# A change to a kernel

A Trainium2 kernel in raw Bass. Each change is traced through the code before it is run; then its result is given, and at the end why.

## The inputs

From the reference program:

~~~python
D_MODEL = 1024
BATCH = 1
SEQ = 256
DEPTH = 2
N_A_LAYERS = DEPTH // 2
N_B_LAYERS = DEPTH - N_A_LAYERS
LRU_WIDTH = D_MODEL * 3 // 2
LRU_BLOCKS = 16
LRU_BLOCK_W = LRU_WIDTH // LRU_BLOCKS
CONV_WIDTH = 4
LRU_C = 8.0
N_Q_HEADS = 16
N_KV_HEADS = 2
GROUP = N_Q_HEADS // N_KV_HEADS
HEAD_DIM = 64
ATT_WIDTH = N_Q_HEADS * HEAD_DIM
WINDOW = 128
BLOCK = 128
EPS = 1e-6
DEPTH_2 = 1
N_HEADS_MOBA = 8
N_HEADS_SB = 8
D_MOBA = N_HEADS_MOBA * HEAD_DIM
D_SB = N_HEADS_SB * HEAD_DIM
MOBA_BLOCK = 256
MOBA_TOP_K = 3
Q_CHUNK = 128
ROPE_THETA = 500000.0
ROPE_DIM = HEAD_DIM // 4
D_FF = 2816
FFN_RES = 0.5
D_IN = 3 * D_MOBA + 3 * D_SB + 2 * D_MODEL
NEG = -1e30
_drawn_inputs = setup_inputs
def setup_inputs(seed=0):
    out = dict(first_inputs(seed))
    for name, value in second_inputs(seed + 1).items():
        if name != "x":
            out[name + "_2"] = value
    return out
def setup_inputs(seed=0):
    import zlib
    import numpy as np
    out = dict(_drawn_inputs(seed))
    spreads = {}
    factors = {'a_norm_g': 5.197,
     'a_gate_r_b': 8.0,
     'a_gate_i_b': 8.0,
     'kv_norm_g': 8.0,
     'k_norm_g': 8.0,
     'b_norm_g': 8.0,
     'q_norm_g': 8.0,
     'sinks': 41.343,
     'ffn1_norm_2': 21.744,
     'mix_norm_2': 21.824,
     'b_gate_2': 200.0,
     'ffn2_norm_2': 23.864}
    for name, (base, spread) in spreads.items():
        noise = np.random.default_rng([zlib.crc32(name.encode()), seed]).standard_normal(out[name].shape)
        drawn = base * np.exp(spread * noise) if base else spread * noise
        out[name] = __import__('jax').numpy.asarray(drawn.astype(out[name].dtype))
    for name, factor in factors.items():
        out[name] = (out[name] * factor).astype(out[name].dtype)
    return out
~~~

## The kernel

This version passes the check below. Parts that the changes do not touch are left out, as marked.

~~~python
from contextlib import ExitStack
import numpy as np
import concourse.bass as bass
from concourse import mybir
F32 = mybir.dt.float32
F32R = mybir.dt.float32r
I32 = mybir.dt.int32
ACT = mybir.ActivationFunctionType
ALU = mybir.AluOpType
AX = mybir.AxisListType
P = 128
T = 256
TB = T // P
D = 1024
KD = D // P
LRU = 1536
LT = LRU // P
# ... lines 18 to 21 left out
HD = 64
NQ = 16
NH = 8
DFF = 2816
FT = DFF // P
EPS = 1e-6
SCALE = HD ** -0.5
FFN_RES = 0.5
SLOPES = [float(np.float32(2.0 ** (-8.0 * (h + 1) / NQ))) for h in range(NQ)]
SC = T + P
# ... lines 32 to 38 left out
HALF = 4 * T
RING = 4
# ... lines 41 to 46 left out
H_RI = [8, 14, 16, 18]
def half_of(chunk):
    return 2 * chunk + 2 * sum(h <= 2 * chunk + 2 * g for g, h in enumerate(H_RI))
CONV_W, CONV_B, BR, BI, LAM = 0, 48, 60, 72, 84
ROWS_A = 96
# ... lines 52 to 54 left out
IDENT, TRI, DIST, CMASK, SBMASK, FREQ = 0, 128, 256, 512, 768, 1152
N_CONST = FREQ + ROT
# ... lines 57 to 61 left out
LAG = 4
# ... lines 63 to 65 left out
def fill(counts, first, r):
    return range(first + sum(counts[:r]), first + sum(counts[:r + 1]))
def swa_bank(s):
    return 0 if s == 2 else 4 + s % 2
# ... lines 70 to 75 stand in the diff
    return 7 if c == 2 else 4 + c % 2
def constants():
    c = np.zeros((P, N_CONST), np.float32)
    p = np.arange(P)[:, None]
    j = np.arange(P)[None, :]
    c[:, IDENT:IDENT + P] = p == j
# ... lines 82 to 91 left out
def build(nc, I, out):
    ctx = ExitStack()
    with ctx:
        def sb(name, shape, dt=F32):
            return ctx.enter_context(nc.sbuf_tensor(name, shape, dt))
        def sem(name):
            return ctx.enter_context(nc.semaphore(name))
        stage = sb("stage", [P, 2, 2, HALF])
        w_hi = sb("w_hi", [P, RING, HALF], F32R)
# ... lines 101 to 108 stand in the diff
        rows_b = sb("rows_b", [ROWS_B, P])
        par_n = sb("par_n", [P, KD])
        par_a = sb("par_a", [P, ROWS_A])
        par_b = sb("par_b", [P, ROWS_B])
        con = sb("con", [P, N_CONST])
        ones = sb("ones", [P, P])
        eps = sb("eps", [P, 1])
        pos = sb("pos", [P, TB], I32)
        angle = sb("angle", [P, 3, TB * ROT])
        sink = sb("sink", [P, NQ])
# ... lines 119 to 124 left out
        n_std = sb("n_std", [P, TB])
        n_rstd = sb("n_rstd", [P, TB])
        spread = sb("spread", [P, T])
        fin_gain = sb("fin_gain", [P, D])
        fin_ms, fin_ba = sb("fin_ms", [P, 4]), sb("fin_ba", [P, TB])
        head_sq = sb("head_sq", [P, 5 * 8])
        head_std = sb("head_std", [P, 5 * 8])
        head_inv = sb("head_inv", [P, 5 * 8])
# ... lines 133 to 141 stand in the diff
        SQ, XNF = 24, 32
        x_tok = tiles(12, 8).rearrange("p (b d) -> p b d", b=TB)
        x_rst = tiles(XNF, 8).rearrange("p (b d) -> p b d", b=TB)
        XB, GATE, RR, II, AA = 0, 12, 24, 36, 48
        gate_hi = tiles(AA, 14).rearrange("p (g w n) -> p g w n", g=2, w=2)
        x_in, con_in = [sem(f"x_in{tb}") for tb in range(TB)], sem("con_in")
        xs_a, xs_d, xt_done, w_first, w_first_hi, ms_part = (
            sem(n) for n in ("xs_a", "xs_d", "xt_done", "w_first", "w_first_hi", "ms_part"))
        rows_n_in, rows_a_in, rows_b_in = sem("rows_n_in"), sem("rows_a_in"), sem("rows_b_in")
        pos_in, sink_in, id_in = sem("pos_in"), sem("sink_in"), sem("id_in")
        stage_in = [sem(f"stage_in{q}") for q in range(4)]
        gate_in = [sem("gate_in0"), sem("gate_in1")]
        set_done = sem("set_done")
        hi_done, w_done, ring_free = sem("hi_done"), sem("w_done"), sem("ring_free")
# ... lines 156 to 161 stand in the diff
        ri_sig = sem("ri_sig")
# ... lines 163 to 178 stand in the diff
        m_raw, rope_a, rope_done = sem("m_raw"), sem("rope_a"), sem("rope_done")
        rope_turn, rope_out = sem("rope_turn"), sem("rope_out")
        z_done, z_sb, sb_abs, sb_exp, sb_ln, sp_done, c_done, d_done, w_exp = (
            sem(n) for n in ("z_done", "z_sb", "sb_abs", "sb_exp", "sb_ln", "sp_done", "c_done", "d_done", "w_exp"))
        ym_hi, ym_lo, g_sig = sem("ym_hi"), sem("ym_lo"), sem("g_sig")
        br_done, mg_a, mg_b, mg_f, mg_hi, mg_lo = (
            sem(n) for n in ("br_done", "mg_a", "mg_b", "mg_f", "mg_hi", "mg_lo"))
        fin_acc, fin_sq, fin_g, fin_bias, fin_std, fin_inv = (
            sem(n) for n in ("fin_acc", "fin_sq", "fin_g", "fin_bias", "fin_std", "fin_inv"))
        fin_gain_in, fin_a, fin_d, out_done = sem("fin_gain_in"), sem("fin_a"), sem("fin_d"), sem("out_done")
        def source(n):
            for g, h in enumerate(H_RI):
                if n in (h, h + 1):
                    return (gate_st, gate_hi)[g // 2][:, g % 2, n - h, :], gate_in[g // 2], 16 * 2 * len(GATE_PIECES)
            chunk = next(c for c in range(C_END) if half_of(c) == n - n % 2)
            return stage[:, chunk % 2, n % 2, :], stage_in[2 * (chunk % 2) + n % 2], 16 * (chunk // 2 + 1)
# ... lines 195 to 203 stand in the diff
        def stick_z(n):
            return flat[:, 48 * T + (n % 6) * SC:48 * T + (n % 6 + 1) * SC]
        def stick_sp(n):
            return flat[:, 24 * T + (n % 2) * SC:24 * T + (n % 2 + 1) * SC]
        def stick_ln(n):
            return flat[:, 27 * T + (n % 3) * SC:27 * T + (n % 3 + 1) * SC]
# ... lines 210 to 218 left out
        ident = con[:, IDENT:IDENT + P]
        GAINS = [par_n[:, :]] + [par_b[:, g:g + KD] for g in (KV_G, B_G, F1_G, MIX_G, F2_G, FIN_G)]
# ... lines 221 to 288 left out
        def _(pool):
# ... lines 290 to 329 left out
                i3 = tiles(II + 3 * g, 3)
                pool.tensor_tensor(i3, i3, tiles(RR + 3 * g, 3), ALU.mult).then_inc(lru_b, 1)
# ... lines 332 to 338 stand in the diff
                pool.wait_ge(sq_add, 3 * n - 1)
                plus(0, 4, 2)
                pool.wait_ge(sq_add, 3 * n)
                pool.tensor_tensor(tiles(SQ), tiles(SQ), tiles(SQ + 1), ALU.add).then_inc(sq_sum, 1)
# ... lines 343 to 356 stand in the diff
                    pool.tensor_scalar(dist_bias(r + 3), con[:, DIST:DIST + T], -SLOPES[r + 3], 1.0, ALU.mult, ALU.mult)\
                        .then_inc(bias_ready, 1)
# ... lines 359 to 361 left out
            pool.dma_start(fin_gain[:, :], I["final_norm_2"].rearrange("(o d) -> o d", o=1).to_broadcast([P, D]))\
# ... lines 363 to 368 left out
        def _(pe):
            SPLIT = ((w_hi, a_hi), (w_hi, a_lo), (w_lo, a_hi))
            def passes(dst, slot, c, k, start, stop):
                for n, (w, a) in enumerate(SPLIT):
                    mm = pe.matmul(dst, w[:, slot, c:c + P],
# ... lines 374 to 376 left out
            def by_token(dst, slot, c, n, k, tb, start, stop):
                for i, (w, a) in enumerate(SPLIT):
                    mm = pe.matmul(dst, a[:, k, tb * P:(tb + 1) * P], w[:, slot, c:c + n],
                                   start=start and i == 0, stop=stop and i == 2, skip_group_check=True)
                return mm
            def turn_ahead(k):
# ... lines 383 to 389 left out
                for tb in range(TB):
                    mm = pe.transpose(bank[5 + k % 3][:, tb * P:(tb + 1) * P], x_rst[:, tb, k * P:(k + 1) * P], ident)
                mm.then_inc(xt_done, 1)
            def col_half(chunk, h, b, first_tile=0, normed=None, ready=None, token=False):
                half = half_of(chunk) + h
                if chunk == C_X and h == 0:
                    pe.wait_ge(w_first, 1)
                else:
                    pe.wait_ge(w_done, half + 1 if ready is None else ready)
                for kk in range(4):
                    k = 4 * h + kk
                    if chunk == C_X:
                        if k == 2:
                            pe.wait_ge(w_done, 1)
                        if k < KD - 2:
                            turn_ahead(k + 2)
                    if normed is not None:
                        pe.wait_ge(xl_ready, KD * normed + k + 1)
                    if token:
                        for tb in range(TB):
                            mm = by_token(bank[b][:, tb * T:(tb + 1) * T], half % RING, kk * T, T,
                                          first_tile + k, tb, k == 0 and tb == 0, k == KD - 1)
                        continue
# ... lines 413 to 418 stand in the diff
                    col_half(chunk, h, b, **kw)
            def row_half(chunk, h, k, acc=(0, 1, 2, 3), first=False, last=None, ready=None, later=None):
                half = half_of(chunk) + h
                pe.wait_ge(w_done, half + 1 if ready is None else ready)
                for m in range(KD):
                    if later is not None and m == KD // 2:
                        pe.wait_ge(*later)
                    mm = passes(bank[acc[m // 2]][:, (m % 2) * T:(m % 2 + 1) * T], half % RING, m * P, k,
                                first and m % 2 == 0, last is not None)
                    if last is not None and m in (1, 3, 5):
                        mm.then_inc(last, 1)
                mm.then_inc(ring_free, 1)
            def token_bank(tb, h):
                return bank[2 * tb + h]
            def row_by_token(half, k, tb, h):
                slot, t, c = half % RING, slice(tb * P, (tb + 1) * P), slice(h * 512, (h + 1) * 512)
                for w, a in ((w_hi, a_lo), (w_lo, a_hi), (w_hi, a_hi)):
                    mm = pe.matmul(token_bank(tb, h)[:, :], a[:, k, t], w[:, slot, c], start=False, stop=w is w_hi and a is a_hi,
                                   skip_group_check=True)
                return mm
            def down_by_token(c_down, first):
# ... lines 440 to 444 left out
                for c in range(10):
                    pe.wait_ge(ff_lo, first + c + 1)
                    for r in range(2):
                        half = half_of(c_down + c) + r
# ... lines 449 to 470 left out
            def mean_squares(n, b):
                pe.wait_ge(sq_sum, n)
                for tb in range(TB):
                    mm = pe.matmul(bank[b][:, tb:tb + 1], tiles(SQ)[:, tb * P:(tb + 1) * P], ones[:, 0:1],
                                   start=True, stop=True)
                mm.then_inc(ms_ready, 1)
            def roots(n, b):
                pe.wait_ge(rstd_ready, n + 1)
                for tb in range(TB):
                    mm = pe.matmul(bank[b][:, tb * P:(tb + 1) * P], n_rstd[:, tb:tb + 1].to_broadcast([P, P]),
                                   ident, start=True, stop=True)
                mm.then_inc(rb_ready, 1)
# ... lines 483 to 490 left out
            for tb in range(TB):
                pe.wait_ge(x_in[tb], 16)
                for m in range(KD):
                    c = (m % 2) * T + tb * P
                    mm = pe.transpose(bank[m // 2][:, c:c + P], x_tok[:, tb, m * P:(m + 1) * P], ident)
# ... lines 496 to 500 left out
            def gates(g):
                banks = ((0, 1, 2), (3, 6, 7))[g % 2]
                for w in range(2):
                    half = H_RI[g] + w
                    pe.wait_ge(w_done, half + 1)
                    if w == 0:
                        pe.wait_ge(xbl, (3 * g + 2) // 2 + 1)
                        if g == 1:
                            pe.wait_ge(par_ready, 2)
# ... lines 510 to 512 left out
                    for k, m, c in GATE_TILES:
                        q = 3 * w + m
                        done[m] += 1
                        mm = passes(bank[banks[q // 2]][:, (q % 2) * T:(q % 2 + 1) * T], half % RING, c, 8 + 3 * g + k,
                                    done[m] == 1 and q % 2 == 0, done[m] == (2, 3, 2)[m])
                    mm.then_inc(ring_free, 1)
            for c in range(6):
                if c == 1:
                    pe.wait_ge(par_ready, 1)
                if c >= 2:
                    pe.wait_ge(conv_x, 2 * (c - 1))
# ... lines 524 to 533 stand in the diff
            pe.wait_ge(conv_x, LT)
            for c in range(6):
                if c == 2:
# ... lines 537 to 550 left out
            def head_turn(n):
# ... lines 552 to 555 left out
                for m in range(2):
                    for tb in range(TB):
                        mm = pe.transpose(bank[6 + n % 2][:, m * T + tb * P:m * T + (tb + 1) * P],
# ... lines 559 to 583 left out
            def scores_of_two(n, q, k, t):
                if n < NQ:
                    pe.wait_ge(hn_done, 2 + n // 4)
                if n >= 2:
                    pe.wait_ge(s_max, 2 * n)
                for c, w, keys in ((0, P, P), (P, T, T)):
                    for i in range(2):
                        r = slice(i * HD, (i + 1) * HD)
                        mm = pe.matmul(bank[i][:, c:c + w], q[r, t * T + c:t * T + c + P], k[r, 0:keys],
                                       start=True, stop=True)
                        if c:
                            mm.then_inc(s_done, 1)
            def turn(n):
                pe.wait_ge(p_norm, 2 * n + 2)
                if n >= 2:
# ... lines 599 to 605 stand in the diff
                for i in range(2):
                    pe.matmul(bank[o][i * HD:(i + 1) * HD, c:c + T], v[i][0], w[i][:, 0:T], start=True, stop=False,
                              skip_group_check=True)
                for i in range(2):
                    pe.matmul(bank[o][i * HD:(i + 1) * HD, c + P:c + T], v[i][1], w[i][:, T:SC], start=False, stop=True,
                              skip_group_check=True).then_inc(o_done, 1)
            def gated_out(c, h):
                if c == 0 and h == 0:
                    pe.wait_ge(s_max, 2 * NQ)
# ... lines 615 to 620 left out
            for r in range(NQ + LAG + 2):
# ... lines 622 to 625 left out
                if r >= LAG + 2 and (r - LAG) % 2:
# ... lines 627 to 630 left out
                    if n % 4 == 0 and n >= 8:
                        pe.wait_ge(o_out, n // 4 - 1)
# ... lines 633 to 639 left out
                if r > NQ:
                    gated_out(*divmod(r - NQ - 1, 2))
            for j in range(LAG + 1, 6):
                gated_out(*divmod(j, 2))
            pe.wait_ge(yb_lo, 4)
            row_tail(C_BO + 3, 14, acc=(0, 1, 4, 5), last=acc_done)
# ... lines 646 to 662 stand in the diff
                with pe.Fori(0, (FT // 2 - 3) // 2) as i:
                    pair(3, i)
                    pair(4, i)
                if n == 1:
                    down_by_token(c_down, first)
                    return
                for c in range(2):
                    pe.wait_ge(ff_lo, first + c + 1)
                    for h in range(2):
                        row_half(c_down + c, h, 8 + 2 * c + h, first=c == 0 and h == 0)
                base = half_of(c_down)
                with pe.Fori(0, 4) as i:
                    for c in range(2):
                        pe.wait_ge(ff_lo, i * 2 + (first + c + 3))
# ... lines 677 to 692 left out
            for j in range(12):
# ... lines 694 to 698 left out
                if j in MIX_TURN:
# ... lines 700 to 703 left out
                    for t in range(2):
                        for tb in range(TB):
                            mm = pe.transpose(bank[6][:, t * T + tb * P:t * T + (tb + 1) * P],
# ... lines 707 to 710 left out
            for r in range(NH + LAG + 2):
# ... lines 712 to 716 left out
                if r >= LAG + 2 and (r - LAG) % 2:
                    h = r - LAG - 3
                    pe.wait_ge(t_out, NQ + h + 2)
                    pe.wait_ge(m_val, 2)
                    values_of_two(NQ + h, 6 + h // 4,
                                  [[v[:, tb * 512 + i * HD:tb * 512 + (i + 1) * HD] for tb in range(TB)] for i in (h, h + 1)],
                                  [prob_t(NQ + h), prob_t(NQ + h + 1)])
                for j in fill(MOBA_FILL, 12, r):
                    mix_half(j)
            pe.wait_ge(m_raw, 8)
# ... lines 727 to 739 stand in the diff
                    pe.wait_ge(m_val, 4)
                if 2 <= r < NH + 2:
                    n = r - 2
# ... lines 743 to 778 left out
        def _(act):
            def f(out_, in_, func, **kw):
                return nc.scalar.activation(out_, in_, func, **kw)
            def hi(n, i=0, step=0):
                if n >= half_of(C_END):
                    return
                src, landed, count = source(n)
                act.wait_ge(landed, count + i * (16 * step // 4))
                if n >= RING:
                    act.wait_ge(ring_free, n - RING + 1 + i * step)
# ... lines 789 to 813 stand in the diff
            act.wait_ge(x_in[0], 16)
            f(tiles(SQ, 4), x_tok[:, 0, :], ACT.Square, accum_out=n_ms[:, 0:1]).then_inc(ms_ready, 1)
            act.wait_ge(x_in[1], 16)
            f(tiles(SQ + 4, 2), x_tok[:, 1, 0:2 * T], ACT.Square, accum_out=fin_ms[:, 0:1]).then_inc(ms_part, 1)
            act.wait_ge(set_done, 2)
            act.wait_ge(ms_ready, 2)
            f(n_std[:, :], n_ms[:, :], ACT.Sqrt, scale=1.0 / D, bias=eps[:, 0:1]).then_inc(std_ready, 1)
# ... lines 821 to 823 left out
            def normalised_hi(k):
                act.wait_ge(xt_done, k + 1)
                f(a_hi[:, k, :], bank[5 + k % 3][:, 0:T], ACT.Identity, scale=GAINS[0][:, k:k + 1]).then_inc(xh_ready, 1)
# ... lines 827 to 940 left out
            def tok_out(n):
# ... lines 942 to 945 left out
                for tb in range(TB):
                    y = f(by_tok(n)[:, tb * w:(tb + 1) * w], bank[swa_bank(n)][:, tb * T:tb * T + w], ACT.Identity,
                          scale=n_rstd[:, tb:tb + 1])
# ... lines 949 to 957 left out
            def head_out(n):
                act.wait_ge(hn_turn, n + 1)
                f(tiles(41, 2) if n == 0 else tiles(2 * n - 2, 2), bank[6 + n % 2][:, :], ACT.Identity,
                  scale=par_b[:, K_G:K_G + 1] if n == 0 else q_gain[:, 0:1]).then_inc(hn_done, 1)
            act.wait_ge(qg_ready, 1)
            def swa_slot(j):
# ... lines 964 to 973 left out
                for n in HEAD_TURN.get(j, ()):
                    head_out(n)
                hi(48 + j)
# ... lines 977 to 997 stand in the diff
            def gate_silu(c):
                act.wait_ge(q_raw, c + 1)
# ... lines 1000 to 1006 stand in the diff
                    turned(r - LAG)
                if r in SWA_HI:
                    swa_slot(SWA_HI[r])
                if r == NQ - 1:
                    act.preload_act_table(ACT.Silu)
                if r == NQ:
# ... lines 1013 to 1023 left out
            hi(68)
            hi(69)
            norm(2, half_of(C_F1), [(3, 0)])
# ... lines 1027 to 1044 stand in the diff
                      tiles(44 + 2 * (j % 2), 2), ACT.Copy).then_inc(ff_hi, 1)
                for j in range(3):
                    pair(j)
                with act.Fori(0, (FT // 2 - 3) // 2) as i:
                    pair(3, i)
                    pair(4, i)
                if n == 0:
                    act.wait_ge(trig_r, 1)
                    r, r_abs = (angle[:, i, :].rearrange("p (b n) -> p b n", b=TB) for i in (1, 2))
                    f(sine[:, :, 0:ROT], r, ACT.Sin, scale=-1.0).then_inc(trig_abs, 1)
# ... lines 1055 to 1068 left out
            def mix_values(c):
                act.wait_ge(ring_free, half_of(C_MIX) + 2 * c + 2)
                for tb in range(TB):
                    at = (16 if c < 6 else 20) * T + tb * 512 + (c % 2) * T
                    v = f(flat[:, at:at + T], bank[4 + c % 2][:, tb * T:(tb + 1) * T], ACT.Identity,
                          scale=n_rstd[:, tb:tb + 1])
                v.then_inc(m_val, 1)
            def branch_hi(b):
                act.wait_ge(o_done, NQ + 4 * b + 4)
                f(wide(a_hi[:, 8 + 2 * b:10 + 2 * b, :]), bank[6 + b % 2][:, :], ACT.Copy).then_inc(ym_hi, 1)
            H_M = half_of(C_MIX)
            def mix_slot(j):
                if j == 3:
                    root(3)
                if j in MIX_TURN:
                    n = MIX_TURN[j]
                    act.wait_ge(rope_turn, n + 1)
                    f(tiles(2 * n, 2), bank[6][:, :], ACT.Copy, scale=SCALE if n < 2 else 1.0).then_inc(rope_out, 1)
                hi(H_M + 4 + j)
                if j in (9, 11, 21, 23):
                    mix_values(j // 2)
            for j in range(12):
                mix_slot(j)
# ... lines 1092 to 1098 stand in the diff
                    for j in fill(MOBA_FILL, 12, r - 1):
                        mix_slot(j)
                if r == LAG + 6:
# ... lines 1102 to 1104 left out
            for r in range(NH + 5):
                if r < NH:
                    act.wait_ge(z_sb, r + 1)
# ... lines 1108 to 1111 left out
                    f(stick_ln(r), stick_ln(r), ACT.Exp, scale=-1.0).then_inc(sb_exp, 1)
# ... lines 1113 to 1168 left out
        def _(dve):
            def lo(n, i=0, step=0):
                if n >= half_of(C_END):
                    return
                src, landed, count = source(n)
                w = src.shape[-1]
                dve.wait_ge(hi_done, n + 1 + i * step)
                dve.tensor_tensor(w_lo[:, n % RING, 0:w], src, w_hi[:, n % RING, 0:w].bitcast(F32), ALU.subtract)\
                    .then_inc(w_done, 1)
# ... lines 1178 to 1184 left out
            def add(n, b, scale=1.0):
                if b == 3:
                    dve.wait_ge(ring_free, half_of(NEXT[n]))
                else:
                    dve.wait_ge(acc_done, 3 * n + b + 2)
                x, acc = wide(xres[:, 2 * b:2 * b + 2, :]), bank[(0, 1, 4, 5)[b] if n == 2 else b]
                dve.scalar_tensor_tensor(x, acc[:, :], scale, x, ALU.mult, ALU.add).then_inc(x_ready, 1)
            def residual(n, scale=1.0):
                for b in range(4):
                    add(n, b, scale)
            def root_inv(n):
# ... lines 1196 to 1202 stand in the diff
                lo(half)
                lo(half + 1)
                for b in range(5):
                    if b < 4:
                        add(n, b, scale)
# ... lines 1208 to 1216 left out
            def roots_out(n, b=3):
                dve.wait_ge(rb_ready, n)
                dve.tensor_copy(spread[:, :], bank[b][:, 0:T]).then_inc(rb_sb, 1)
                dve.wait_ge(rb_sb, n)
            def rooted(t, b, scale=1.0):
                y = tiles(t, 2).rearrange("p (t n) -> p t n", t=2)
                x = bank[b][:, :].rearrange("p (t n) -> p t n", t=2)
                by = spread[:, :].unsqueeze(1).to_broadcast([P, 2, T])
                if scale == 1.0:
                    return dve.tensor_tensor(y, x, by, ALU.mult)
                return dve.scalar_tensor_tensor(y, x, scale, by, ALU.mult, ALU.mult)
# ... lines 1228 to 1230 left out
            dve.tensor_tensor_reduce(tiles(SQ + 6, 2), x_tok[:, 1, 2 * T:D], x_tok[:, 1, 2 * T:D], 1.0, 0.0, ALU.mult, ALU.add,
                                     accum_out=fin_ms[:, 1:2]).then_inc(ms_part, 1)
# ... lines 1233 to 1255 left out
            dve.tensor_tensor(w_lo[:, 0, 2 * T:HALF], stage[:, 0, 0, 2 * T:HALF], w_hi[:, 0, 2 * T:HALF].bitcast(F32),
                              ALU.subtract).then_inc(w_done, 1)
# ... lines 1258 to 1260 left out
            for k in range(4, KD):
                normalised_lo(k)
# ... lines 1263 to 1269 stand in the diff
                low(8 + 2 * c, tiles(XB + 2 * c, 2), 2).then_inc(xbl, 1)
            e, den, z, z2, ser, big = (lam[:, j, :] for j in range(1, 7))
            def lam_after(step):
                dve.wait_ge(lam_step, step)
            def lam_ratio(n):
                if n == 9:
                    dve.wait_ge(lam_e, 2)
                    dve.tensor_scalar(den, e, 2.0, 1.0, ALU.add, ALU.mult).then_inc(lam_step, 1)
                    dve.tensor_scalar(big, par_a[:, LAM:LAM + LT], -1.0, 0.0, ALU.mult, ALU.max).then_inc(lam_step, 1)
                if n == 10:
                    lam_after(2)
                    dve.reciprocal(z, den).then_inc(lam_step, 1)
# ... lines 1282 to 1435 left out
                swa_slot(j)
            def masked_max(n, bias, floor):
# ... lines 1438 to 1459 stand in the diff
                dve.wait_ge(silu_b, c + 1)
                dve.wait_ge(o_out, c + 1)
# ... lines 1462 to 1466 left out
            def heads_out(b):
                dve.wait_ge(o_done, 4 * b + 4)
                dve.tensor_copy(tiles(16 + 2 * b, 2), bank[6 + b % 2][:, :]).then_inc(o_out, 1)
            for r in range(NQ + 2):
                if r < NQ:
# ... lines 1472 to 1478 stand in the diff
                    heads_out((r - 11) // 3)
            gated(0)
# ... lines 1481 to 1496 left out
            def angles():
# ... lines 1498 to 1509 left out
                step(dve.tensor_scalar(turns, t, -ROUND, 1.0, ALU.add, ALU.mult))
                for part in TURN_PARTS:
                    step(dve.scalar_tensor_tensor(r, turns, -part, r, ALU.mult, ALU.add))
                dve.tensor_scalar(r, r, -PI_LOW, PI_LOW, ALU.max, ALU.min).then_inc(trig_r, 1)
            def ffn(n, c_pair, c_down):
# ... lines 1515 to 1533 stand in the diff
                    if j:
                        lo(base + 4 * j + 3, i, 8)
                    dve.wait_ge(ff_hi, first + j + 1 + i * 2)
                    if j < 3:
                        low(8 + 2 * j, hid, 2).then_inc(ff_lo, 1)
                    else:
                        at = bass.ds(i * 4 + (8 + 2 * j), 2)
# ... lines 1541 to 1607 left out
            for j in range(12):
                mix_slot(j)
            for r in range(NH + 5):
# ... lines 1611 to 1617 stand in the diff
                if r == LAG + 6:
                    branch_lo(0)
            branch_lo(1)
            dve.wait_ge(o_done, NQ + NH)
            for r in range(NH + 5):
                if r < NH:
                    dve.wait_ge(z_done, r + 1)
                    if r >= 6:
                        dve.wait_ge(o_done, NQ + NH + r - 5)
                    dve.tensor_tensor(stick_z(r), bank[r % 2][:, 0:SC], con[:, SBMASK:SBMASK + SC], ALU.add)\
                        .then_inc(z_sb, 1)
# ... lines 1629 to 1740 left out
~~~

## The check

Each version is built for the chip and then run in the instruction-level simulator with its race detector on. The run must end, and the outputs must be finite and agree with the reference within bounds. A version can fail by a data race, a semaphore race, a deadlock, NaN or inf, wrong values, a read of memory that it has not written, or a refusal by the build. The simulator fills memory that was never written with NaN and refuses most reads of bytes that still belong to an earlier tile.

## Change 1, to the kernel above

~~~diff
--- before.py
+++ after.py
@@ -70,6 +70,10 @@
 MERGED = [(0, 1), (1, 1), (2, 2), (4, 2), (6, 2)]
 WARM = (8, 3)
 TOKEN_BANKS = [(0, 0), (0, 1), (1, 0), (1, 1)]
+def ffn_two(n, j, u):
+    return ((3, 1), (2, 0))[j][u] if n == 0 and j < 2 else 2 - 2 * (j % 2) + u
+def ffn_parts(n, j, u):
+    return n * FT + 2 * j + u + 1
 def gate_bank(c):
     return (4, 5, 7)[c % 3]
 def mix_bank(c):
@@ -101,8 +105,8 @@
         w_lo = sb("w_lo", [P, RING, HALF], F32R)
         gate_st = sb("gate_st", [P, 2, 2, GATE_COLS])
         xres = sb("xres", [P, KD, T])
-        a_hi = sb("a_hi", [P, 30, T], F32R)
-        a_lo = sb("a_lo", [P, 30, T], F32R)
+        acts = sb("acts", [P, 2, 30, T], F32R)
+        a_hi, a_lo = acts[:, 0, :, :], acts[:, 1, :, :]
         arena = sb("arena", [P, 62, T])
         rows_n = sb("rows_n", [KD, P])
         rows_a = sb("rows_a", [ROWS_A, P])
@@ -133,9 +137,9 @@
         top = sb("top", [P, 2 * (NQ + NH)])
         ntop = sb("ntop", [P, 2 * (NQ + NH)])
         rsum = sb("rsum", [P, 2 * (NQ + NH)])
-        esink = sb("esink", [P, 2 * (NQ + NH)])
         rden = sb("rden", [P, 2 * (NQ + NH)])
-        bank = [ctx.enter_context(nc.psum_tensor(f"bank{b}", [P, 512], F32)) for b in range(8)]
+        two = [ctx.enter_context(nc.psum_tensor(f"bank{2 * b}", [P, 2, 512], F32)) for b in range(4)]
+        bank = [two[b // 2][:, b % 2, :] for b in range(8)]
         def tiles(t, n=1):
             return arena[:, t:t + n, :].rearrange("p t n -> p (t n)")
         flat = arena[:, :, :].rearrange("p t n -> p (t n)")
@@ -156,6 +160,7 @@
         acc_done, x_ready, sq_ready, ms_ready = sem("acc_done"), sem("x_ready"), sem("sq_ready"), sem("ms_ready")
         std_ready, rstd_ready, rb_ready, rb_sb = sem("std_ready"), sem("rstd_ready"), sem("rb_ready"), sem("rb_sb")
         xn_ready, xh_ready, xl_ready = sem("xn_ready"), sem("xh_ready"), sem("xl_ready")
+        xh_second = sem("xh_second")
         par_t, par_ready, lam_e, lam_step, lam_ready = (
             sem(n) for n in ("par_t", "par_ready", "lam_e", "lam_step", "lam_ready"))
         conv_b, conv_s, conv_x, xbh, xbl = sem("conv_b"), sem("conv_s"), sem("conv_x"), sem("xbh"), sem("xbl")
@@ -163,16 +168,17 @@
         lru_a, lru_t, lru_aa, lru_m, lru_s, lru_bx, lru_b, lru_h, lru_silu = (
             sem(n) for n in ("lru_a", "lru_t", "lru_aa", "lru_m", "lru_s", "lru_bx", "lru_b", "lru_h", "lru_silu"))
         gate_raw, y_f, y_hi, y_lo = sem("gate_raw"), sem("y_f"), sem("y_hi"), sem("y_lo")
-        qg_ready = sem("qg_ready")
+        qg_ready, sink_col = sem("qg_ready"), sem("sink_col")
         hn_inv = sem("hn_inv")
         v_raw, tok_raw = sem("v_raw"), sem("tok_raw")
         sq_add, sq_sum = sem("sq_add"), sem("sq_sum")
         q_raw, hn_sq, hn_sum, hn_std, hn_tok, hn_turn, hn_done = (
             sem(n) for n in ("q_raw", "hn_sq", "hn_sum", "hn_std", "hn_tok", "hn_turn", "hn_done"))
-        bias_ready, s_done, s_max, s_neg, p_exp, den_sum, den_inv, p_norm, t_done, t_out, o_done, o_out = (
-            sem(n) for n in ("bias_ready", "s_done", "s_max", "s_neg", "p_exp", "den_sum", "den_inv", "p_norm",
+        bias_ready, s_done, s_max, s_neg, p_exp, den_inv, p_norm, t_done, t_out, o_done, o_out = (
+            sem(n) for n in ("bias_ready", "s_done", "s_max", "s_neg", "p_exp", "den_inv", "p_norm",
                              "t_done", "t_out", "o_done", "o_out"))
         ff_g, ff_u, m_val = sem("ff_g"), sem("ff_u"), sem("m_val")
+        ff_low, ff_add = sem("ff_low"), sem("ff_add")
         silu_b, yb_f, yb_hi, yb_lo = sem("silu_b"), sem("yb_f"), sem("yb_hi"), sem("yb_lo")
         ff_silu, ff_f, ff_hi, ff_lo = sem("ff_silu"), sem("ff_f"), sem("ff_hi"), sem("ff_lo")
         trig_s, trig_r, trig_abs, trig_ready = sem("trig_s"), sem("trig_r"), sem("trig_abs"), sem("trig_ready")
@@ -195,9 +201,13 @@
         def wide(t3):
             return t3.rearrange("p t n -> p (t n)")
         def score_buf(n):
-            return flat[:, 24 * T + n % (LAG + 1) * SC:24 * T + (n % (LAG + 1) + 1) * SC]
+            at = 24 * T + n % (LAG + 1) * (SC + 2)
+            return flat[:, at:at + SC + 2]
+        def score_parts(n, sinks):
+            s = score_buf(n)
+            return [s[:, 0:P + sinks], s[:, P + 1:SC + 1 + sinks]]
         def prob_t(n):
-            at = 24 * T + (LAG + 1 + n % 3) * SC
+            at = 59 * T if n % 3 == 2 else 24 * T + (LAG + 1) * (SC + 2) + n % 3 * SC
             return flat[:, at:at + SC]
         def dist_bias(n):
             return tiles(53 + n % 6)
@@ -332,7 +342,7 @@
             def square_sums(n):
                 def plus(a, b, w):
                     pool.tensor_tensor(tiles(SQ + a, w), tiles(SQ + a, w), tiles(SQ + b, w), ALU.add).then_inc(sq_add, 1)
-                pool.wait_ge(xl_ready, KD * (n + 1 + (n > 1)))
+                pool.wait_ge(xl_ready, KD * (n + 2))
                 pool.wait_ge(sq_ready, 4 * n)
                 plus(0, 2, 2)
                 plus(4, 6, 2)
@@ -343,14 +353,18 @@
             square_sums(1)
             def normalise(n):
                 pool.wait_ge(den_inv, n + 1)
+                for q, s in enumerate(score_parts(n, 0)):
+                    pool.tensor_scalar(s, s, rden[:, 2 * n + q:2 * n + q + 1], 1.0, ALU.mult, ALU.mult).then_inc(p_norm, 1)
+            def sinks_beside(n):
                 s = score_buf(n)
-                pool.tensor_scalar(s[:, 0:P], s[:, 0:P], rden[:, 2 * n:2 * n + 1], 1.0, ALU.mult, ALU.mult)\
-                    .then_inc(p_norm, 1)
-                pool.tensor_scalar(s[:, P:SC], s[:, P:SC], rden[:, 2 * n + 1:2 * n + 2], 1.0, ALU.mult, ALU.mult)\
-                    .then_inc(p_norm, 1)
+                pool.tensor_copy(s[:, P:P + 1], sink[:, n:n + 1])
+                pool.tensor_copy(s[:, SC + 1:SC + 2], sink[:, n:n + 1]).then_inc(sink_col, 1)
             pool.wait_ge(con_in, 16)
             pool.wait_ge(hn_done, 1)
+            pool.wait_ge(sink_in, 16)
             for r in range(-3, NQ + 2):
+                if 0 <= r + 2 < NQ:
+                    sinks_beside(r + 2)
                 if r + 3 < NQ:
                     if r >= 3:
                         pool.wait_ge(s_max, 2 * (r - 2))
@@ -413,6 +427,24 @@
                     for m in range(2):
                         mm = passes(bank[b][:, m * T:(m + 1) * T], half % RING, kk * T + m * P,
                                     first_tile + k, k == 0 and m == 0, k == KD - 1)
+                mm.then_inc(ring_free, 1)
+            def wide_half(chunk, h, p, normed=None, ready=None):
+                half = half_of(chunk) + h
+                pe.wait_ge(w_done, half + 1 if ready is None else ready)
+                for kk in range(4):
+                    k = 4 * h + kk
+                    if normed is not None:
+                        pe.wait_ge(xl_ready, KD * normed + k + 1)
+                    for m in range(2):
+                        c = kk * T + m * P
+                        if k == 0:
+                            pe.matmul(two[p][:, m, :], w_hi[:, half % RING, c:c + P], acts[:, :, k, :],
+                                      start=True, stop=False, skip_group_check=True)
+                        mm = pe.matmul(two[p][:, m, 0:T], w_lo[:, half % RING, c:c + P], a_hi[:, k, :],
+                                       start=False, stop=False, skip_group_check=True)
+                        if k:
+                            mm = pe.matmul(two[p][:, m, :], w_hi[:, half % RING, c:c + P], acts[:, :, k, :],
+                                           start=False, stop=k == KD - 1, skip_group_check=True)
                 mm.then_inc(ring_free, 1)
             def col_chunk(chunk, b, **kw):
                 for h in range(2):
@@ -524,10 +556,10 @@
                 col_chunk(C_X + c, 4 + c % 2, normed=0)
                 if c == 0:
                     pe.wait_ge(rows_a_in, 16 * 5)
-                    pe.wait_ge(x_ready, 4)
-                    pe.transpose(bank[3][:, 0:ROWS_A], rows_a[:, :], con[0:ROWS_A, IDENT:IDENT + ROWS_A])\
+                    pe.transpose(bank[7][:, 0:ROWS_A], rows_a[:, :], con[0:ROWS_A, IDENT:IDENT + ROWS_A])\
                         .then_inc(par_t, 1)
                 if c == 3:
+                    pe.wait_ge(x_ready, 4)
                     gates(0)
             for g in range(1, LG):
                 gates(g)
@@ -599,7 +631,8 @@
                     pe.wait_ge(t_out, n - 1)
                 p = score_buf(n)
                 for c in range(3):
-                    mm = pe.transpose(bank[2 + n % 2][:, c * P:(c + 1) * P], p[:, c * P:(c + 1) * P], ident)
+                    at = c * P + (c > 0)
+                    mm = pe.transpose(bank[2 + n % 2][:, c * P:(c + 1) * P], p[:, at:at + P], ident)
                 mm.then_inc(t_done, 1)
             def values_of_two(n, o, v, w):
                 c = (n // 2 % 2) * T
@@ -646,17 +679,20 @@
             def ffn(n, c_pair, c_down, normed):
                 first = n * (FT // 2)
                 def pair(j, i=0, normed=None):
+                    if j == 2:
+                        pe.wait_ge(rb_sb, 2 * n + 2)
                     if j >= 2:
-                        pe.wait_ge(ff_u, first + j - 1 + i * 2)
+                        pe.wait_ge(ff_add, ffn_parts(n, *((1, 0) if j == 2 else (j - 2, 1))) + i * 4)
                     for u in range(2):
                         for h in range(2):
                             half = half_of(c_pair) + 4 * j + 2 * u + h
-                            col_half(c_pair + u, h, 6 - 2 * (j % 2) + u, normed=normed if u == 0 else None,
-                                     ready=half + 1 + i * 8)
-                            if j == 0 and (u, h) == (1, 1):
-                                mean_squares(2 * n + 2, 2)
+                            wide_half(c_pair + u, h, ffn_two(n, j, u), normed=normed if u == 0 else None,
+                                      ready=half + 1 + i * 8)
                             if j == 1 and (u, h) == (0, 0):
-                                roots(2 * n + 2, 3)
+                                pe.wait_ge(ff_add, ffn_parts(n, 0, 0))
+                                mean_squares(2 * n + 2, 6 - 2 * n)
+                            if j == 1 and (u, h) == (0, 1):
+                                roots(2 * n + 2, 7 - 2 * n)
                 pair(0, normed=normed)
                 pair(1)
                 pair(2)
@@ -727,13 +763,16 @@
             pe.wait_ge(s_max, 2 * (NQ + NH))
             v = tiles(20, 4)
             for r in range(NH + 5):
-                if r < NH:
+                if r < NH and r % 2 == 0:
                     if r >= 2:
-                        pe.wait_ge(z_sb, r - 1)
-                    q, k, z = tiles(8 + r // 2), tiles(12 + r // 2), bank[r % 2]
-                    s = slice((r % 2) * HD, (r % 2 + 1) * HD)
-                    pe.matmul(z[:, 0:T], k[s, 0:P], q[s, 0:T], start=True, stop=True)
-                    pe.matmul(z[:, T:SC], k[s, P:T], q[s, P:T], start=True, stop=True).then_inc(z_done, 1)
+                        pe.wait_ge(z_sb, r)
+                    q, k = tiles(8 + r // 2), tiles(12 + r // 2)
+                    for i in range(2):
+                        s = slice(i * HD, (i + 1) * HD)
+                        pe.matmul(bank[i][:, 0:T], k[s, 0:P], q[s, 0:T], start=True, stop=True)
+                    for i in range(2):
+                        s = slice(i * HD, (i + 1) * HD)
+                        pe.matmul(bank[i][:, T:SC], k[s, P:T], q[s, P:T], start=True, stop=True).then_inc(z_done, 1)
                 if r == 2:
                     pe.wait_ge(t_out, NQ + NH)
                 if r == 5:
@@ -789,25 +828,35 @@
                 f(w_hi[:, n % RING, 0:src.shape[-1]], src, ACT.Copy).then_inc(hi_done, 1)
             def root(n):
                 act.wait_ge(ms_ready, TB + n)
-                f(n_std[:, :], bank[2][:, 0:TB], ACT.Sqrt, scale=1.0 / D, bias=eps[:, 0:1])\
+                f(n_std[:, :], bank[{2: 6, 4: 4}.get(n, 2)][:, 0:TB], ACT.Sqrt, scale=1.0 / D, bias=eps[:, 0:1])\
                     .then_inc(std_ready, 1)
             def gained_hi(s, dst, k):
-                f(a_hi[:, dst + k, :], xres[:, k, :], ACT.Identity, scale=GAINS[s][:, k:k + 1]).then_inc(xh_ready, 1)
+                f(a_hi[:, dst + k, :], xres[:, k, :], ACT.Identity, scale=GAINS[s][:, k:k + 1])\
+                    .then_inc(xh_second if s == 2 else xh_ready, 1)
             def norm(n, half, sets):
                 act.preload_act_table(ACT.Sqrt)
                 for h in range(2):
                     hi(half + h)
+                def squares(b):
+                    f(tiles(SQ + 2 * b, 2), wide(xres[:, 2 * b:2 * b + 2, :]), ACT.Square).then_inc(sq_ready, 1)
                 for b in range(4):
                     act.wait_ge(x_ready, 4 * n + b + 1)
                     for k in (2 * b, 2 * b + 1):
                         gained_hi(*sets[0], k)
                     if b == 3:
                         hi(half + 2)
-                    f(tiles(SQ + 2 * b, 2), wide(xres[:, 2 * b:2 * b + 2, :]), ACT.Square).then_inc(sq_ready, 1)
+                    if len(sets) == 1:
+                        squares(b)
+                    elif b:
+                        for k in (2 * b - 2, 2 * b - 1):
+                            gained_hi(*sets[1], k)
+                if len(sets) > 1:
+                    gained_hi(*sets[1], KD - 2)
+                    gained_hi(*sets[1], KD - 1)
                 hi(half + 3)
-                for s, dst in sets[1:]:
-                    for k in range(KD):
-                        gained_hi(s, dst, k)
+                if len(sets) > 1:
+                    for b in range(4):
+                        squares(b)
             act.preload_act_table(ACT.Sqrt)
             act.dma_start(ident, I["constants"][:, IDENT:IDENT + P]).then_inc(id_in, 16)
             act.dma_start(rows_n[:, :], I["a_norm_g"].rearrange("o (k p) -> (o k) p", p=P)).then_inc(rows_n_in, 16)
@@ -977,21 +1026,19 @@
             for j in range(min(SWA_HI.values())):
                 swa_slot(j)
             act.preload_act_table(ACT.Exp)
-            def softmax_exp(n, sinks=None):
+            def softmax_exp(n, sinks):
                 act.wait_ge(s_neg, n + 1)
-                s = score_buf(n)
-                e = f(s[:, 0:P], s[:, 0:P], ACT.Exp, bias=ntop[:, 2 * n:2 * n + 1], accum_out=rsum[:, 2 * n:2 * n + 1])
-                e = f(s[:, P:SC], s[:, P:SC], ACT.Exp, bias=ntop[:, 2 * n + 1:2 * n + 2],
-                      accum_out=rsum[:, 2 * n + 1:2 * n + 2])
-                if sinks is not None:
-                    e = f(esink[:, 2 * n:2 * n + 2], ntop[:, 2 * n:2 * n + 2], ACT.Exp, bias=sinks)
+                if sinks:
+                    act.wait_ge(sink_col, n + 1)
+                for q, s in enumerate(score_parts(n, sinks)):
+                    at = slice(2 * n + q, 2 * n + q + 1)
+                    e = f(s, s, ACT.Exp, bias=ntop[:, at], accum_out=rsum[:, at])
                 e.then_inc(p_exp, 1)
             def turned(n):
                 act.wait_ge(t_done, n + 1)
                 if n >= 3:
                     act.wait_ge(o_done, n - 2)
                 f(prob_t(n), bank[2 + n % 2][:, 0:SC], ACT.Copy).then_inc(t_out, 1)
-            act.wait_ge(sink_in, 16)
             def out_hi(c):
                 act.wait_ge(yb_f, c + 1)
                 f(wide(a_hi[:, 8 + 2 * c:10 + 2 * c, :]), tiles(16 + 2 * c, 2), ACT.Copy).then_inc(yb_hi, 1)
@@ -1000,7 +1047,7 @@
                 f(tiles(8 + 2 * c, 2), tiles(8 + 2 * c, 2), ACT.Silu).then_inc(silu_b, 1)
             for r in range(NQ + LAG):
                 if r < NQ:
-                    softmax_exp(r, sink[:, r:r + 1])
+                    softmax_exp(r, 1)
                 if r == NQ:
                     gate_silu(0)
                 if r >= LAG:
@@ -1027,18 +1074,25 @@
             def ffn(n, c_pair, c_down):
                 first, base = n * (FT // 2), half_of(c_pair) + 4
                 def pair(j, i=0):
+                    def low_part(u):
+                        act.wait_ge(ring_free, base + 4 * j - 2 + 2 * u + i * 8)
+                        f(tiles((40, 36)[u] + 2 * (j % 2), 2).rearrange("p (t n) -> p t n", t=2),
+                          two[ffn_two(n, j, u)][:, :, T:2 * T], ACT.Copy).then_inc(ff_low, 1)
                     hi(base + 4 * j, i, 8)
+                    low_part(0)
                     hi(base + 4 * j + 1, i, 8)
                     if j == 0:
                         hi(base + 2)
+                        low_part(1)
+                        hi(base + 3)
                         root(2 * n + 2)
                         act.preload_act_table(ACT.Silu)
-                        hi(base + 3)
                     act.wait_ge(ff_g, first + j + 1 + i * 2)
                     gate = tiles(40 + 2 * (j % 2), 2)
                     f(gate, gate, ACT.Silu).then_inc(ff_silu, 1)
                     if j:
                         hi(base + 4 * j + 2, i, 8)
+                        low_part(1)
                         hi(base + 4 * j + 3, i, 8)
                     act.wait_ge(ff_f, first + j + 1 + i * 2)
                     f(wide(a_hi[:, bass.ds(i * 4 + (8 + 2 * j), 2), :]) if j >= 3 else wide(a_hi[:, 8 + 2 * j:10 + 2 * j, :]),
@@ -1092,7 +1146,7 @@
             act.preload_act_table(ACT.Exp)
             for r in range(NH + 5):
                 if r < NH:
-                    softmax_exp(NQ + r)
+                    softmax_exp(NQ + r, 0)
                 if LAG <= r < NH + LAG:
                     turned(NQ + r - LAG)
                 if r >= 1:
@@ -1196,7 +1250,10 @@
                 dve.wait_ge(std_ready, n + 1)
                 dve.reciprocal(n_rstd[:, :], n_std[:, :]).then_inc(rstd_ready, 1)
             def gained_lo(s, dst, k):
-                dve.wait_ge(xh_ready, KD * s + k + 1)
+                if s == 2:
+                    dve.wait_ge(xh_second, k + 1)
+                else:
+                    dve.wait_ge(xh_ready, KD * (s - (s > 2)) + k + 1)
                 dve.scalar_tensor_tensor(a_lo[:, dst + k, :], xres[:, k, :], GAINS[s][:, k:k + 1],
                                          a_hi[:, dst + k, :].bitcast(F32), ALU.mult, ALU.subtract).then_inc(xl_ready, 1)
             def norm(n, scale, half, sets):
@@ -1263,7 +1320,7 @@
             lo(2)
             lo(3)
             dve.wait_ge(par_t, 2)
-            dve.tensor_copy(par_a[:, :], bank[3][:, 0:ROWS_A]).then_inc(par_ready, 1)
+            dve.tensor_copy(par_a[:, :], bank[7][:, 0:ROWS_A]).then_inc(par_ready, 1)
             dve.wait_ge(par_ready, 2)
             def xb_lo(c):
                 dve.wait_ge(xbh, c + 1)
@@ -1438,22 +1495,17 @@
                 dve.wait_ge(s_done, n + 1)
                 if n > LAG:
                     dve.wait_ge(t_done, n - LAG)
-                s, ps = score_buf(n), bank[n % 2]
+                ps = bank[n % 2]
                 for q, (c, w) in enumerate(((0, P), (P, T))):
-                    dve.tensor_tensor_reduce(s[:, c:c + w], ps[:, c:c + w], bias[:, T - w:T], 1.0, floor, ALU.add, ALU.max,
+                    dve.tensor_tensor_reduce(score_parts(n, 0)[q], ps[:, c:c + w], bias[:, T - w:T], 1.0, floor, ALU.add, ALU.max,
                                              accum_out=top[:, 2 * n + q:2 * n + q + 1]).then_inc(s_max, 1)
                 dve.wait_ge(s_max, 2 * n + 2)
                 dve.tensor_scalar(ntop[:, 2 * n:2 * n + 2], top[:, 2 * n:2 * n + 2], -1.0, 1.0, ALU.mult, ALU.mult)\
                     .then_inc(s_neg, 1)
-            def inverse_sum(n, sinks):
+            def inverse_sum(n):
                 dve.wait_ge(p_exp, n + 1)
                 c = slice(2 * n, 2 * n + 2)
-                total = rsum
-                if sinks:
-                    dve.tensor_tensor(esink[:, c], esink[:, c], rsum[:, c], ALU.add).then_inc(den_sum, 1)
-                    dve.wait_ge(den_sum, n + 1)
-                    total = esink
-                dve.reciprocal(rden[:, c], total[:, c]).then_inc(den_inv, 1)
+                dve.reciprocal(rden[:, c], rsum[:, c]).then_inc(den_inv, 1)
             dve.wait_ge(sink_in, 16)
             dve.wait_ge(con_in, 16)
             def gated(c):
@@ -1472,7 +1524,7 @@
                     dve.wait_ge(bias_ready, r + 1)
                     masked_max(r, dist_bias(r), sink[:, r:r + 1])
                 if r >= 2:
-                    inverse_sum(r - 2, True)
+                    inverse_sum(r - 2)
                 if r in SWA_LO:
                     swa_slot(SWA_LO[r])
                 if r in (11, 14):
@@ -1515,19 +1567,33 @@
                 first, base = n * (FT // 2), half_of(c_pair) + 4
                 def pair(j, i=0):
                     gate, up, hid = (tiles(t + 2 * (j % 2), 2) for t in (40, 36, 44))
+                    def both_parts(u):
+                        dve.wait_ge(ff_low, ffn_parts(n, j, u) + i * 4)
+                        y = (gate, up)[u].rearrange("p (t n) -> p t n", t=2)
+                        dve.tensor_tensor(y, y, two[ffn_two(n, j, u)][:, :, 0:T], ALU.add).then_inc(ff_add, 1)
+                    def rooted_sum(u, scale=1.0):
+                        dve.wait_ge(ff_add, ffn_parts(n, j, u) + i * 4)
+                        y = (gate, up)[u].rearrange("p (t n) -> p t n", t=2)
+                        by = spread[:, :].unsqueeze(1).to_broadcast([P, 2, T])
+                        if scale == 1.0:
+                            return dve.tensor_tensor(y, y, by, ALU.mult)
+                        return dve.scalar_tensor_tensor(y, y, scale, by, ALU.mult, ALU.mult)
                     lo(base + 4 * j, i, 8)
+                    both_parts(0)
+                    if j:
+                        rooted_sum(0).then_inc(ff_g, 1)
                     lo(base + 4 * j + 1, i, 8)
                     if j == 0:
                         lo(base + 2)
+                        both_parts(1)
+                        lo(base + 3)
                         root_inv(2 * n + 2)
-                        lo(base + 3)
-                        roots_out(2 * n + 2)
-                    dve.wait_ge(ring_free, base + 4 * j - 2 + i * 8)
-                    rooted(40 + 2 * (j % 2), 6 - 2 * (j % 2)).then_inc(ff_g, 1)
+                        roots_out(2 * n + 2, 7 - 2 * n)
+                        rooted_sum(0).then_inc(ff_g, 1)
                     if j:
                         lo(base + 4 * j + 2, i, 8)
-                    dve.wait_ge(ring_free, base + 4 * j + i * 8)
-                    rooted(36 + 2 * (j % 2), 7 - 2 * (j % 2), FFN_RES if n == 1 else 1.0).then_inc(ff_u, 1)
+                        both_parts(1)
+                    rooted_sum(1, FFN_RES if n == 1 else 1.0).then_inc(ff_u, 1)
                     dve.wait_ge(ff_silu, first + j + 1 + i * 2)
                     dve.wait_ge(ff_u, first + j + 1 + i * 2)
                     dve.tensor_tensor(hid, gate, up, ALU.mult).then_inc(ff_f, 1)
@@ -1611,7 +1677,7 @@
                 if r < NH:
                     masked_max(NQ + r, con[:, CMASK:CMASK + T], -3e38)
                 if 2 <= r < NH + 2:
-                    inverse_sum(NQ + r - 2, False)
+                    inverse_sum(NQ + r - 2)
                 if r >= 1:
                     for j in fill(MOBA_FILL, 12, r - 1):
                         mix_slot(j)
~~~

### Trace

1. The hunks in order.
- `ffn_two`, `ffn_parts`: PSUM pair and count per FFN chunk.
- `acts` holds `a_hi`/`a_lo`; `two` holds bank pairs; `esink` goes.
- New semaphores `xh_second`, `sink_col`, `ff_low`, `ff_add`; `den_sum` goes.
- Score buffers widen to 386 columns; every third `prob_t` moves to 59*T.
- Pool: `square_sums` count, `sinks_beside`, `normalise`.
- PE: `wide_half`; `rows_a` transpose to bank 7; shifted `turn`; FFN waits; stick scores by twos.
- ACT: `root` bank, `norm` order, `softmax_exp`, `low_part`.
- DVE: `gained_lo`, `par_a` source, `masked_max`, `inverse_sum`, FFN `both_parts`/`rooted_sum`.

2. `wide_half`: is each operand legal? `acts[:, :, k, :]` is 2 x 256 = 512 moving columns with an outer step of 7680 elements; the output `two[p][:, m, :]` is 512 fp32, one 2 KiB bank. The Trainium skill's PSUM page limits a matmul output to one bank, and this meets it. At k=0 the wide product has `start=True` and sets bits over all 512 columns; `w_lo` x `a_hi` then adds to columns 0:256. For k=1..7 both add. m=0 and m=1 are separate banks, so neither start clears the other's bits. The sum of columns 0:256 and 256:512 is the former three products.

3. Counts. With H = `half_of(c_pair)`, `low_part` waits `base + 4 * j - 2 + 2 * u`, which is H+2 and H+4 at j=0, H+6 and H+8 at j=1, and 8 more per loop trip. Those are the ends of the matching halves. ACT issues u=0, u=1 for every j, so `ff_low` reaches `n * FT + 2 * j + u + 1` exactly; DVE's `ff_add` likewise. Eleven pairs give 22 = `FT`.

4. Bank reuse, n=0. Pairs use j=0: 3,1; j=1: 2,0; j=2: 2,3; j=3: 0,1. At j=2 PE waits `ff_add` 3, covering (0,0) and (1,0), and `rb_sb` 2, covering banks 6 and 7 used for the norm. At j=3 it waits 4, covering (0,1) and (1,1). At j=4 it waits 6. In loop trip i=1, `pair(3,1)` is j=5 and waits 8, which is (3,1). For n=1, j=0: 2,3; j=1: 0,1; j=2 waits 25, covering 23 and 24. These orders hold.

5. Do `mean_squares` and `roots` meet a reader? PE waits `ffn_parts(n, 0, 0)` first. n=0 then writes bank 6 and bank 7, both in `two[3]`, whose pair (0,0) has been added; n=1 uses 4 and 5 in `two[2]`, likewise. `root` maps 2 to 6 and 4 to 4, and `roots_out` gets 7 and 5. They agree.

6. Do the down-projections into banks 0 to 3 overwrite pair 9, which now sits in `two[0]`, `two[1]`? Pair 10 waits only for pair 8's sums. However, its last half needs `lo(base + 4*9 + 3)`, which DVE issues after `rooted_sum(1)` of pair 9, itself behind `dve.wait_ge(ff_add, ffn_parts(n, 9, 1))`. That implies both reads of pair 9. The seeding lines of `down_by_token` are left out, but anything after the pairs follows that `w_done`. Closed by the `lo` placement.

7. Does the FFN cycle? At j=0 ACT does hi(H+4), low 0, hi(H+5), hi(H+6), low 1, hi(H+7), root. PE's half H+4 needs only lo(H+4); it then waits `ff_add` of u=0, which DVE reaches next. `roots` follows half H+5, and lo(H+5) precedes `root_inv`. DVE's lo(H+7) is before `root_inv`, and hi(H+7) needs only half H+3. Steady pairs: hi(+2) needs half 4j+2, whose weights came in the previous pair; DVE waits `ff_silu` after `both_parts(1)`, and ACT's silu lies before `low_part(1)`. No ring forms.

8. Tile reuse in the FFN: may `low_part(j)` overwrite tiles 40/36 still in use by pair j-2? ACT waited `ff_f` of j-2 before its hidden copy, and that product is the last reader. First-pair predecessors, such as the K tile 41, were read by PE before the FFN's `ring_free`.

9. Sinks. The parts are columns 0:129 and 129:386, with the sinks at 128 and 385. Transposes take 0, 129, 257, so skip column 128 and stop at 385. `masked_max` writes parts without sinks. Exp of sink plus `ntop` joins `rsum`, equal to the old `esink` sum. `sinks_beside` waits `sink_in`, and exp waits `sink_col` n+1. Two Pool copies carry one increment, on the later; the Trainium skill gives GpSimd as per-core strict FIFO, and the instruction completes when all cores finish.

10. Does head n's sink overwrite a column that ACT still holds for n-5? `sinks_beside(n)` runs in trip r=n-2. The line calling `normalise` is left out; the loop bound NQ+2 fits `normalise(r-2)`, so trip n-3 waited `den_inv` for n-5, after its exp. No printed line contradicts it. In the MOBA phase the flag is 0, so no sink is expected.

11. Space: five score buffers take 1930, two prob slots end at 2698, under the former 3072. Stick regions end at 24T+1920, and DVE waits `o_done` NQ+NH before them. The third prob slot is 59T to 60.5T, inside 62 tiles, beyond `dist_bias` (53..58) and `stick_z` (48T..57T). Other holders of tiles 59 and 60 in left-out lines are not visible; `gate_hi` covers them only until the LRU gates.

12. `rows_a` into bank 7: `turn_ahead` used bank 7 at k=2 and k=5. The chunk c=0 waited `xl_ready` 8, after the ACT and DVE reads. The next printed writer is `gates(1)`, with `pe.wait_ge(par_ready, 2)`. `x_ready` 4 moved before `gates(0)`, the next user of banks 0 to 2; bank 3 comes later.

13. `xh_ready`: set 0 gives 8, set 1 reaches 16, set 2 now counts on `xh_second`, set 3 starts at 16. `KD * (s - (s > 2)) + k + 1` gives 17 for s=3. `xl_ready` still counts 24 after set 2, and Pool waits 24, 32, 40 for n=1, 2, 3. With two sets, squares now follow `hi(half + 3)`, needing only PE halves already possible. No cycle.

14. Set 2 is now written to `a_hi` from b=1. Could PE still read these tiles in the last row chunk? The destination tile is in left-out lines. A destination clear of the last two row tiles is safe; no printed line shows an overlap.

15. Stick scores: at r=2 PE waits `z_sb` 2, so banks 0 and 1 were read; r=4 waits 4, r=6 waits 6. Heads 0 to 5 need no `o_done` on DVE, so r=6 is reachable; DVE r=7 needs `z_done` 8, issued at r=6. Row tiles 0 and 64 write different banks, as the PSUM page's warning on row tiles requires.

16. No fault follows from the printed lines. The riskiest new access is the FFN's use of banks 0 to 3 just before the down-projection, closed by lo(base + 4j + 3) behind the `ff_add` wait. The unseen points include the set 2 destination and tile 59. The forecast is a pass.

Verdict before the run: it passes the check (chance of passing: 77 in 100).

### Result

The version passed the check. It also gave the right result on a Trainium2 chip.

## Why change 1 passed

A near version deadlocked:

~~~text
DeadlockException: Deadlock detected!
simulate(): machine quiescent with 14 timeline(s) still parked — deadlock:
  Core 0: DVE waits for ACT, ACT waits for PE, PE waits for DVE.
  The program has branches, so an instruction said to be still to come may never run.
  Core 0: DVE is stuck at I-8109 (TensorTensor, kernel.py:1230): hi_done (Sem122) is 82 and must be >= 83. ACT I-6637 (Activation, kernel.py:820) would add 1, but ACT is stuck at it; 103 more instructions would add to it.
  Core 0: ACT is stuck at I-6637 (Activation, kernel.py:820): ring_free (Sem12
~~~

From that version to this one:

~~~diff
--- before.py
+++ after.py
@@ -681,5 +681,5 @@
                 def pair(j, i=0, normed=None):
                     if j == 2:
-                        pe.wait_ge(rb_sb, 2 * n + 3)
+                        pe.wait_ge(rb_sb, 2 * n + 2)
                     if j >= 2:
                         pe.wait_ge(ff_add, ffn_parts(n, *((1, 0) if j == 2 else (j - 2, 1))) + i * 4)
~~~

The easiest place to break is the start of the third FFN pair on PE, `pe.wait_ge(rb_sb, 2 * n + 2)`. With n=0 that pair uses `two[2]` and `two[3]`, and `two[3]` holds banks 6 and 7, where `mean_squares` and `roots` have just written. With n=1 it uses banks 4 and 5 likewise.

The count is right because `roots_out(2 * n + 2, 7 - 2 * n)` adds one to `rb_sb` and then itself waits for its own index, so the value is 2 for n=0 and 4 for n=1.

The near version asked for 3. That increment comes from a later norm, which DVE cannot reach: PE waits for DVE. ACT then waits on `ring_free`, which PE would raise, and DVE waits for `hi_done` 83 from ACT, as the message prints. Likely these are the first `hi` and `lo` of pair 2; the PE instruction is not in the printed part.

The rule, that a wait may ask only for increments whose issuer can run first, comes from the code and the message. In the printed order the wait is also implied: `ff_add` 3 comes from DVE after `roots_out`. A version without the wait was not run.

The trace in hindsight. The forecast was right. Step 4 decided it: `rb_sb` 2 protects banks 6 and 7. It took the value as reachable without tracing it to `roots_out`, and step 7, which closed with "No ring forms", left that PE wait out of its cycle. Recounted, 2 and 4 are exactly what `roots_out` gives.

Steps 10, 11 and 14 rested on left-out lines: the call of `normalise`, other holders of tiles 59 and 60, and the destination of set 2. The simulator pass leaves no failure there in the run made, and the separate chip run gave the right result; neither shows which unseen lines hold the order.

To carry over. When a change makes PE wait on a running semaphore before reusing PSUM banks, count the increments its issuer can make before it needs PE again; one too many closes a cycle, here through DVE and ACT.
